# A change to a kernel

A Trainium2 kernel in Tile. Each change is traced through the code before it is run; then its result is given, and at the end why.

## The inputs

From the reference program:

~~~python
D_MODEL = 1024
BATCH = 1
SEQ = 512
DEPTH = 1
CHUNK = 64
HEAD_DIM = 64
N_HEADS_SB = 4
N_HEADS_CH = 8
CONV_CH = 256
CONV_WIDTH = 3
N_PREV_CHUNKS = 8
BAND = (N_PREV_CHUNKS + 1) * CHUNK
REL_CLIP = 128
Q_BLOCK = 128
D_SB = N_HEADS_SB * HEAD_DIM
D_CH = N_HEADS_CH * HEAD_DIM
D_MIX = D_SB + D_CH + CONV_CH
D_IN = 3 * D_SB + 3 * D_CH + 3 * CONV_CH
N_OUT_GROUPS = D_MIX // HEAD_DIM
D_FF = ((8 * D_MODEL // 3 + 255) // 256) * 256
EPS = 1e-6
CONV_CH_2 = D_MODEL
CONV_WIDTH_2 = 31
N_Q_HEADS = 16
N_KV_HEADS = 2
GROUP = N_Q_HEADS // N_KV_HEADS
ATTN_W = N_Q_HEADS * HEAD_DIM
KV_W = N_KV_HEADS * HEAD_DIM
WINDOW = 128
BLOCK = 128
ROPE_THETA = 10000.0
PEER_HEADS = 8
N_KEYS = 128
N_EXPERTS = N_KEYS * N_KEYS
PEER_DKEY = 256
PEER_DHALF = PEER_DKEY // 2
PEER_TOPK = 16
PEER_CHUNK = 128
IN_COLS = 2 * CONV_CH_2 + ATTN_W + 2 * KV_W + 2 * D_MODEL
NEG = -1e30
_drawn_inputs = setup_inputs
def setup_inputs(seed=0):
    out = dict(first_inputs(seed))
    for name, value in second_inputs(seed + 1).items():
        if name != "x":
            out[name + "_2"] = value
    return out
def setup_inputs(seed=0):
    import zlib
    import numpy as np
    out = dict(_drawn_inputs(seed))
    spreads = {}
    factors = {'q_norm_w': 4.404,
     'k_norm_w': 5.506,
     'out_norm_w': 3.567,
     'ffn_norm_w': 4.873,
     'norm1_g_2': 8.0,
     'b_in_2': 8.0,
     'conv_b_2': 64.0,
     'conv_ln_g_2': 64.0,
     'conv_ln_b_2': 64.0,
     'attn_sinks_2': 200.0,
     'norm2_g_2': 64.0,
     'final_g_2': 23.037}
    for name, (base, spread) in spreads.items():
        noise = np.random.default_rng([zlib.crc32(name.encode()), seed]).standard_normal(out[name].shape)
        drawn = base * np.exp(spread * noise) if base else spread * noise
        out[name] = __import__('jax').numpy.asarray(drawn.astype(out[name].dtype))
    for name, factor in factors.items():
        out[name] = (out[name] * factor).astype(out[name].dtype)
    return out
~~~

## The kernel

This version passes the check below. Parts that the changes do not touch are left out, as marked.

~~~python
import math
from itertools import chain
from contextlib import ExitStack
import numpy as np
import concourse.bass as bass
import concourse.tile as tile
from concourse import mybir
F32 = mybir.dt.float32
F32R = mybir.dt.float32r
BF16 = mybir.dt.bfloat16
I32 = mybir.dt.int32
U32 = mybir.dt.uint32
AF = mybir.ActivationFunctionType
ALU = mybir.AluOpType
AX = mybir.AxisListType
PSUM = bass.MemoryType.PSUM
DRAM = bass.MemoryType.DRAM
P = 128
T = 512
D = 1024
KT = 8
NB = 4
EPS = 1e-6
# ... lines 24 to 29 stand in the diff
VORD = list(range(NOCT - 1, NOCT - 1 - NRES, -1)) + list(range(NOCT - NRES))
PAR = {}
_n = 0
for _name, _w in (("attn_norm", 8), ("out_norm", 8), ("ffn_norm", 8), ("qn", 1), ("kn", 1), ("cw1", 6),
                  ("norm1", 8), ("b_in", 42), ("cw2", 248), ("cb2", 8), ("ln_g", 8), ("ln_b", 8),
                  ("norm2", 8), ("final", 8), ("inv", 1), ("sinks", 16), ("bv", 128), ("rbc", 8)):
# ... lines 36 to 38 left out
U_GLU = 24 + 8 + 66
NU_BASE = U_GLU + 42 + 24 + 16
class Merge:
    def __init__(self, **width):
        self.t = 0.0
        self.width = width
        self.active = []
        self.queue = {k: [] for k in width}
    def spawn(self, lane, gen):
        self.queue[lane].append(gen)
        self.fill(lane)
    def fill(self, lane):
        while self.queue[lane] and sum(e[2] == lane for e in self.active) < self.width[lane]:
            self.active.append([self.t, self.queue[lane].pop(0), lane])
    def side(self, lanes=None):
        s = min((e for e in self.active if lanes is None or e[2] in lanes), key=lambda e: e[0])
        self.t = max(self.t, s[0])
        try:
            cost, gap = next(s[1])
        except StopIteration:
            self.active.remove(s)
            self.fill(s[2])
            return
        self.t += cost
        s[0] = self.t + gap
    def drain(self, lanes):
        while any(e[2] in lanes for e in self.active):
            self.side()
    def run(self, gen):
        out = []
        def top():
            out.append((yield from gen))
        for cost in top():
            if isinstance(cost, tuple):
                self.drain(cost)
                continue
            self.t += cost
            while self.active and min(e[0] for e in self.active) <= self.t:
                self.side()
        return out[0]
def body(tc, a, upto=None, auto=False):
    nc = tc.nc
    V, S, G, PE = nc.vector, nc.scalar, nc.gpsimd, nc.tensor
    with ExitStack() as ctx:
        if not auto:
            ctx.enter_context(tc.manual_schedule())
        def mkpool(stack, name, **k):
# ... lines 86 to 99 stand in the diff
        ones = cst.tile([P, P], F32, name="ones")
        V.memset(ones, 1.0)
        nones = cst.tile([P, P], F32, name="nones")
        V.memset(nones, -1.0)
        half = cst.tile([P, 64], F32, name="half")
        V.memset(half, -0.5)
        ident = cst.tile([P, P], F32, name="ident")
        G.affine_select(ident, ones, pattern=[[1, P]], base=0, channel_multiplier=-1,
                        compare_op=ALU.is_equal, fill=0.0)
        ntri = cst.tile([P, P], F32, name="ntri")
        G.affine_select(ntri, nones, pattern=[[-1, P]], base=0, channel_multiplier=1,
                        compare_op=ALU.is_ge, fill=0.0)
        AHEAD = 2
# ... lines 113 to 119 stand in the diff
            i -= NU_BASE
            return (a["u"], i // 2) if i < 128 else (a["v"], (i - 128) // 2)
        def feed(upto_unit):
            upto_unit = min(upto_unit, NU)
            while st["split"] < upto_unit:
                i = st["split"]
                while st["dma"] < min(i + 3, NU):
# ... lines 127 to 133 stand in the diff
                lo = wp.tile([P, D], F32R, tag="wlo", name=f"w{i}l", bufs=3)
                S.activation(hi, r, AF.Copy)
                lo_plan.get(i, V).tensor_tensor(lo, r, hi.bitcast(F32), ALU.subtract)
                parts[i] = (hi, lo)
                st["split"] += 1
# ... lines 139 to 152 left out
        def mm3(out, lh, ll, rh, rl, first, last):
            PE.matmul(out, lh, rl, start=first, stop=False)
            PE.matmul(out, ll, rh, start=False, stop=False)
            PE.matmul(out, lh, rh, start=False, stop=last)
        ph = ExitStack()
# ... lines 158 to 170 stand in the diff
            for k in range(n):
                lh, ll = prod()
                mm3(o, lh, ll, hs[k][0], hs[k][1], k == 0, k == n - 1)
                yield 0.65
            return o
        def split(src, name, scale=None, lo_eng=V):
            h, l = t2(name + "h", F32R), t2(name + "l", F32R)
            if scale is None:
                S.activation(h, src, AF.Copy)
                lo_eng.tensor_tensor(l, src, h.bitcast(F32), ALU.subtract)
            else:
# ... lines 182 to 227 stand in the diff
            V.tensor_scalar(s_[:, 1], s_[:, 0], 1.0 / 64, EPS, ALU.mult, ALU.add)
            G.tensor_tensor(s_[:, 2], s_[:, 1], half[:, :NB], ALU.pow)
            V.tensor_tensor(yg, yg, s_[:, 2][:, :, None].to_broadcast([P, NB, 64]), ALU.mult)
        def y_transpose(k):
            pt = psd(f"yT{k}")
# ... lines 233 to 235 left out
        Q = {}
        def sb_head(h):
# ... lines 238 to 241 left out
            for kb in (3, 2, 1, 0):
# ... lines 243 to 247 left out
                ab = t2(f"ab{h}{kb}")
# ... lines 249 to 281 left out
                y_transpose(h // 2)
            yield 2.1, 0
# ... lines 284 to 293 stand in the diff
                far = nk - near
                sc = psd(f"sc{h}{qb}")
                PE.matmul(sc[:, :nk], q[rows, qb * P:(qb + 1) * P], k[rows, :nk], start=True, stop=True)
                s = t2(f"s{h}{qb}")
                rq = qkr[:, 0, h, qb:qb + 1]
# ... lines 299 to 305 stand in the diff
                pt = psd(f"pt{h}{qb}")
                for kb in range(qb + 1):
                    PE.transpose(pt[:, kb * P:(kb + 1) * P], s[:, kb * P:(kb + 1) * P], ident)
                pT = t2(f"pT{h}{qb}")
                if qb % 2:
                    S.activation(pT[:, :nk], pt[:, :nk], AF.Copy)
# ... lines 312 to 327 left out
        def conv_side(c, ac):
            pt = psd(f"cvt{c}")
            for b in range(NB):
                PE.transpose(pt[:, b * P:(b + 1) * P], ac[:, b * P:(b + 1) * P], ident)
            V.tensor_copy(y_tok[6 + c], pt.rearrange("p (b d) -> p b d", b=NB))
            group_norm(12 + 2 * c)
            group_norm(13 + 2 * c)
# ... lines 335 to 348 stand in the diff
        def v_proj(ncol, name, hs):
            per = D // ncol
            outs = [pmm(f"{name}{b}") for b in range(NB)]
            for k in range(KT):
# ... lines 353 to 356 left out
                for b in range(NB):
                    ts = slice(b * P, (b + 1) * P)
# ... lines 359 to 365 stand in the diff
            tmp = wk.tile([P, NB, 2], F32, tag="qkv", name=f"qkv{s}{i}", bufs=2)
            V.tensor_scalar(tmp, s_[:, :8].rearrange("p (b e) -> p b e", b=NB), 1.0 / 64, EPS, ALU.mult, ALU.add)
            G.tensor_tensor(qkr[:, s, 2 * i:2 * i + 2, :].rearrange("p e b -> p b e"), tmp,
                            half[:, :8].rearrange("p (b e) -> p b e", b=NB), ALU.pow)
            if s == 0:
                V.tensor_scalar(qkr[:, 0, 2 * i:2 * i + 2], qkr[:, 0, 2 * i:2 * i + 2], 0.125, None, ALU.mult)
            yield 0.4, 4.0
            if s == 1:
                rb = psd(f"krb{i}")
                for b in range(NB):
                    for e in range(2):
                        PE.matmul(rb[e * 64:(e + 1) * 64, b * P:(b + 1) * P],
                                  qkr[:, 1, 2 * i + e, b:b + 1].to_broadcast([P, 64]), ident,
                                  start=True, stop=True)
                V.tensor_tensor(kb_t[i], kb_t[i], rb, ALU.mult)
                yield 1.7, 0
        def block1():
# ... lines 383 to 410 stand in the diff
            gs = []
            for i in range(6):
# ... lines 413 to 419 stand in the diff
                hc, ac = t2(f"hc{c}"), t2(f"ac{c}")
                V.tensor_tensor(hc, o, gs[2 + c], ALU.mult)
                V.tensor_scalar(ac, hc, pc("cw1", 4 + c), None, ALU.mult)
                for s in (1, 2):
                    V.scalar_tensor_tensor(ac[:, s:], hc[:, :T - s], pc("cw1", 4 - 2 * s + c), ac[:, s:],
# ... lines 425 to 463 stand in the diff
            nc.scalar.dma_start(pi_, a["pos"].to_broadcast([P, T]))
            ang, kf = t2("ang"), t2("kf")
            V.tensor_copy(ang, pi_)
            V.tensor_scalar(ang, ang, pc("inv"), None, ALU.mult)
            V.tensor_scalar(kf, ang, 1.0 / (2 * math.pi), 12582912.0, ALU.mult, ALU.add)
# ... lines 469 to 477 left out
            S.activation(cos_t, ang, AF.Sin, scale=-1.0, bias=hpi)
            yield 0, 0
        preload("silu_and_others")
        mg.spawn("at", rope_tables())
        acc = run(ffn())
# ... lines 483 to 498 stand in the diff
            if c == 0:
                V.memset(blk, NEG)
            elif c % 2 == 0:
                G.affine_select(blk, zb, pattern=[[1, P]], base=0, channel_multiplier=-1,
                                compare_op=ALU.is_gt, fill=NEG)
# ... lines 504 to 514 stand in the diff
            E, e = (G, "g") if i in CVG else (V, "v")
            acc = t2(f"cy{i}")
            w = lambda j: pc("cw2", i * 31 + j)
            E.tensor_scalar(acc, u, w(30), pc("cb2", i), ALU.mult, ALU.add)
# ... lines 519 to 535 left out
        def layer_norm():
            V.tensor_tensor(s1["v"], s1["v"], s1["g"], ALU.add)
            yield 0, 1.0
            mu = psd("mu")
            PE.matmul(mu, onesd, s1["v"], start=True, stop=True)
            yield 0.9, 0.5
            acc = None
            for i in range(KT):
# ... lines 544 to 553 stand in the diff
            s1.clear()
            cys.clear()
        kt2, v2, q2 = [], [], [None] * KT
        def rope(t, name, put):
            rot = psd(name + "rot")
# ... lines 559 to 567 left out
        def swa(i):
            q, k = q2[i], kt2[0]
            oq = t2(f"oq{i}")
            for n, (pr, e) in enumerate(((0, 0), (0, 1), (1, 0), (1, 1))):
                rows = slice(e * 64, e * 64 + 64)
                head = 2 * i + e
                sc = psd(f"w{i}{n}")
                sv = sc.rearrange("p (b k) -> p b k", b=2)
                PE.matmul(sc, identb, band[:, pr], start=True, stop=False, skip_group_check=True)
                for b in range(2):
                    qb = 2 * pr + b
# ... lines 579 to 585 stand in the diff
                V.tensor_tensor(m[:, 2], m[:, 1], sink, ALU.subtract)
                S.activation(m[:, 3], m[:, 2], AF.Exp)
                s = t2(f"p{i}{n}")
                for b in range(2):
                    S.activation(s[:, b * 256:b * 256 + 256], sv[:, b], AF.Exp, scale=0.125, bias=m[:, 1, b:b + 1],
# ... lines 591 to 605 left out
                for b in range(2):
                    qb = 2 * pr + b
# ... lines 608 to 617 left out
            for b in range(NB):
                PE.transpose(pt[:, b * P:(b + 1) * P], oq[:, b * P:(b + 1) * P], ident)
            os_[i] = split(pt, f"os{i}")
            q2[i] = None
            yield 0.9, 0
# ... lines 623 to 646 stand in the diff
            ga = []
# ... lines 648 to 658 stand in the diff
                V.tensor_tensor(ga[i], ga[i], o, ALU.mult)
            os_.clear()
            yield ("ln",)
            ms = []
            for i in range(KT):
# ... lines 664 to 684 stand in the diff
        ap = mkpool(peer, "ap")
# ... lines 686 to 703 stand in the diff
            V.max(vals[:, 0:8], x)
            V.max_index(idx[:, 0:8], vals[:, 0:8], x)
            V.match_replace(x, vals[:, 0:8], x, -3.0e38)
# ... lines 707 to 717 stand in the diff
                yield 0.9, 0.6
                for b in range(NB):
# ... lines 720 to 732 stand in the diff
            V.tensor_copy(ab[:, 0], pos[:, 1])
# ... lines 734 to 746 stand in the diff
            V.reciprocal(best[:, 2, :, 1], best[:, 2, :, 0])
            V.tensor_tensor(IJG[:, :, 2, h * 16:(h + 1) * 16], best[:, 1],
                            best[:, 2, :, 1:2].to_broadcast([P, NB, 16]), ALU.mult)
            yield 0, 1.0
        g_dr = dr.tile([NOCT, P, NTC, 8, TC], F32, name="g_dr")
        a_dr = [dr.tile([P, 8, T], F32, name=f"a_dr{o}") for o in range(NOCT - NRES)]
        def gates():
            for b in range(NB):
# ... lines 755 to 769 left out
                nxt = hots(0)
                for t0 in range(0, P, 4):
                    o0, o1 = nxt
                    if t0 + 4 < P:
                        nxt = hots(t0 + 4)
# ... lines 775 to 781 left out
                    if t0 % TC == TC - 4:
                        n = (b * P + t0) // TC
                        nc.gpsimd.dma_start(g_dr[:, :, n].rearrange("o i j t -> i o j t"),
                                            stage.rearrange("p (o j) t -> p o j t", o=NOCT))
                    yield 0.86, 0.8
# ... lines 787 to 801 stand in the diff
                    r = yield from linear(h2, f"u{o}{j}")
                    S.activation(ao[:, j], r, AF.Gelu)
                if o < NOCT - NRES:
                    nc.scalar.dma_start(a_dr[o], ao)
# ... lines 806 to 809 left out
        h2.clear()
        ph.close()
        ph = ExitStack()
        ctx.enter_context(ph)
        wk = mkpool(ph, "wk3")
# ... lines 815 to 828 stand in the diff
                                ao[:, j].rearrange("p (c t) -> p c t", c=NTC), go[:, :, j, :], ALU.mult)
                wh, wl = split(w, f"wv{o}{j}")
                vh, vl = unit()
                first, last = n == 0 and j == 0, n == NOCT - 1 and j == 7
                for m in range(KT):
                    ms_ = slice(m * P, (m + 1) * P)
                    mm3(acc8[m], vh[:, ms_], vl[:, ms_], wh, wl, first, last)
        sq = None
# ... lines 837 to 849 stand in the diff
    return list(w.reshape(K // P, P, M // P, P).transpose(2, 0, 1, 3).reshape(-1, 8, P, P)
# ... lines 851 to 859 left out
def layout(inp):
# ... lines 861 to 869 left out
    ga, up = units_of(f["w_gate"][0]), units_of(f["w_up"][0])
# ... lines 871 to 901 left out
    rb = f["rel_bias"][0]
# ... lines 903 to 920 left out
    return dict(
# ... lines 922 to 924 left out
        sk=f["peer_sub_keys_2"][0].reshape(16, P, P).transpose(2, 0, 1).reshape(P, 2048),
        pos=f["positions_2"].reshape(1, T),
# ... lines 927 to 942 left out
~~~

## The check

Each version is built for the chip and then run in the instruction-level simulator with its race detector on. The run must end, and the outputs must be finite and agree with the reference within bounds. A version can fail by a data race, a semaphore race, a deadlock, NaN or inf, wrong values, a read of memory that it has not written, or a refusal by the build. The simulator fills memory that was never written with NaN and refuses most reads of bytes that still belong to an earlier tile. Tile gives a tile its slot at its first write; tiles of one tag take their slots in the order in which the code first writes them, while other ready work may be reordered; a deadlock over slots is found when the kernel is built.

## Change 1, to the kernel above

~~~diff
--- before.py
+++ after.py
@@ -24,6 +24,7 @@
 NEG = -1e30
 NFF = 22
 NOCT = 16
+LANES = 4
 TC = 16
 NTC = T // TC
 NRES = 2
@@ -86,14 +87,14 @@
             return stack.enter_context(tc.tile_pool(name=name, bufs=1, **k))
         cst = mkpool(ctx, "cst")
         wp = mkpool(ctx, "wp")
+        hx = mkpool(ctx, "hx")
         dr = mkpool(ctx, "dr", space=DRAM)
         preload = lambda i: nc.scalar.preload_act_table_set(i)
         xT = cst.tile([P, KT, T], F32, name="xT")
         x_in = a["x_t"].rearrange("p (k t) -> p k t", k=KT)
-        for i in range(2):
-            nc.sync.dma_start(xT[:, 4 * i:4 * i + 4], x_in[:, 4 * i:4 * i + 4])
         par = cst.tile([P, NPAR], F32, name="par")
         nc.scalar.dma_start(par, a["par"])
+        nc.sync.dma_start(xT[:, 0:2], x_in[:, 0:2])
         def pc(name, i=0, n=1):
             c = PAR[name][0] + i
             return par[:, c:c + n]
@@ -113,7 +114,7 @@
         NU = NU_BASE + 256
         st = dict(dma=0, split=0, use=0)
         raws, parts = {}, {}
-        lo_plan = {}
+        lo_plan = {NU_BASE + i: G for i in range(128)}
         def src(i):
             if i < NU_BASE:
                 return a["w"], i // 2
@@ -127,7 +128,13 @@
                     j = st["dma"]
                     t, n = src(j)
                     raws[j // 2] = wp.tile([P, 2, D], F32, tag="raw", name=f"raw{j}", bufs=2)
-                    nc.sync.dma_start(raws[j // 2], t[n].rearrange("p (u c) -> p u c", u=2))
+                    pr_ = t[n].rearrange("p (u c) -> p u c", u=2)
+                    if j == 0:
+                        for e in range(2):
+                            nc.sync.dma_start(raws[0][:, e], pr_[:, e])
+                            nc.sync.dma_start(xT[:, 2 + 3 * e:5 + 3 * e], x_in[:, 2 + 3 * e:5 + 3 * e])
+                    else:
+                        nc.sync.dma_start(raws[j // 2], pr_)
                     st["dma"] += 2
                 r = raws[i // 2][:, i % 2, :]
                 hi = wp.tile([P, D], F32R, tag="whi", name=f"w{i}h", bufs=3)
@@ -158,13 +165,12 @@
         ctx.enter_context(ph)
         wk = mkpool(ph, "wk")
         psm = mkpool(ph, "psm", space=PSUM)
-        NT2 = 64
+        NT2 = 48
         def t2(name, dt=F32):
             return wk.tile([P, T], dt, tag="t2", name=name, bufs=NT2)
         def pmm(name):
-            return psm.tile([P, T], F32, tag="mm", name=name, bufs=4)
-        def psd(name):
-            return psm.tile([P, T], F32, tag="sd", name=name, bufs=4)
+            return psm.tile([P, T], F32, tag="ps", name=name, bufs=8)
+        psd = pmm
         def linear(hs, name):
             o = pmm(name)
             n = len(hs)
@@ -182,46 +188,45 @@
                 S.activation(h, src, AF.Copy, scale=scale)
                 lo_eng.scalar_tensor_tensor(l, src, scale, h.bitcast(F32), ALU.mult, ALU.subtract)
             return h, l
-        def sumsq(acc, xk, k, name):
+        def sumsq(acc, xk, k, name, E=V):
             if k == 0:
                 acc = t2(name + "acc")
                 S.activation(acc, xk, AF.Square)
             else:
                 sq = t2(f"{name}sq{k}")
                 S.activation(sq, xk, AF.Square)
-                V.tensor_tensor(acc, acc, sq, ALU.add)
+                E.tensor_tensor(acc, acc, sq, ALU.add)
             return acc
-        def rms_from(acc, name, mean=1.0 / D):
+        def rms_steps(acc, name, out, gap=0.0):
+            yield 0, gap
             s_ = psd(name + "st")
             for b in range(NB):
                 PE.matmul(s_[:, b:b + 1], acc[:, b * P:(b + 1) * P], ones[:, 0:1], start=True, stop=True)
-            v = wk.tile([P, NB], F32, tag="st4", name=name + "v", bufs=4)
-            V.tensor_scalar(v, s_[:, :NB], mean, EPS, ALU.mult, ALU.add)
-            r = wk.tile([P, NB], F32, tag="st4", name=name + "r", bufs=4)
-            G.tensor_tensor(r, v, half[:, :NB], ALU.pow)
+            v = hx.tile([P, 2, NB], F32, tag="r4", name=name + "v", bufs=2)
+            V.tensor_scalar(v[:, 0], s_[:, :NB], 1.0 / D, EPS, ALU.mult, ALU.add)
+            G.tensor_tensor(v[:, 1], v[:, 0], half[:, :NB], ALU.pow)
+            yield 0.3, 1.6
             rb = psd(name + "rb")
             for b in range(NB):
-                PE.transpose(rb[:, b * P:(b + 1) * P], r[:, b:b + 1].to_broadcast([P, P]), ident)
-            return rb
-        def norm_split(acc, wname, name):
-            if acc is None:
-                for k in range(KT):
-                    acc = sumsq(acc, xT[:, k, :], k, name)
-            rb = rms_from(acc, name)
-            hs = []
-            for k in range(KT):
-                t = t2(f"{name}n{k}")
-                V.scalar_tensor_tensor(t, xT[:, k, :], pc(wname, k), rb, ALU.mult, ALU.mult)
-                hs.append(split(t, f"{name}h{k}", lo_eng=(V, G)[k % 2]))
-            return hs
+                PE.transpose(rb[:, b * P:(b + 1) * P], v[:, 1, b:b + 1].to_broadcast([P, P]), ident)
+            r = hx.tile([P, T], F32, tag="rt", name=name + "r", bufs=2)
+            S.activation(r, rb, AF.Copy)
+            out[:] = [v[:, 1], r]
+            yield 0.9, 0.6
+        def norm_in(k, wname):
+            h = hx.tile([P, T], F32R, tag=f"h{k}", name=f"{wname}h{k}")
+            l = hx.tile([P, T], F32R, tag=f"l{k}", name=f"{wname}l{k}")
+            S.activation(h, xT[:, k, :], AF.Copy, scale=pc(wname, k))
+            V.scalar_tensor_tensor(l, xT[:, k, :], pc(wname, k), h.bitcast(F32), ALU.mult, ALU.subtract)
+            return h, l
         preload("natural_log_exp_and_others")
-        mg = Merge(at=2, ln=1, cv=1, cg=1, oh=1)
+        mg = Merge(at=LANES, ln=1, cv=1, cg=1, ls=1, oh=1)
         run = mg.run
         y_tok = [t2(f"y{k}").rearrange("p (b d) -> p b d", b=NB) for k in range(KT)]
         ys = [None] * KT
         def group_norm(g):
             yg = y_tok[g // 2][:, :, (g % 2) * 64:(g % 2) * 64 + 64]
-            sq = wk.tile([P, NB, 64], F32, tag="gsq", name=f"gsq{g}", bufs=2)
+            sq = wk.tile([P, NB, 64], F32, tag="gsq", name=f"gsq{g}", bufs=1)
             S.activation(sq, yg, AF.Square)
             s_ = wk.tile([P, 3, NB], F32, tag="gst", name=f"gst{g}", bufs=4)
             V.tensor_reduce(s_[:, 0], sq, axis=AX.X, op=ALU.add)
@@ -284,10 +289,10 @@
         def ch_head(h):
             q, k = qb_t[h // 2], kb_t[h // 2]
             rows = slice((h % 2) * 64, (h % 2) * 64 + 64)
-            tb = wk.tile([P, 256], F32, tag="tb", name=f"tb{h}", bufs=2)
+            tb = wk.tile([P, 256], F32, tag="tb", name=f"tb{h}", bufs=5)
             nc.scalar.dma_start(tb, a["tb"][h])
             G.memset(tb[0:64, 192:256], NEG)
-            sm = wk.tile([P, 2, NB], F32, tag="sm", name=f"sm{h}", bufs=3)
+            sm = wk.tile([P, 2, NB], F32, tag="sm", name=f"sm{h}", bufs=5)
             for qb in range(NB):
                 nk = (qb + 1) * P
                 near = min(nk, 256)
@@ -299,7 +304,7 @@
                 V.scalar_tensor_tensor(s[:, far:nk], sc[:, far:nk], rq, tb[:, 256 - near:], ALU.mult, ALU.add)
                 if far:
                     S.activation(s[:, :far], sc[:, :far], AF.Identity, scale=rq, bias=pc("rbc", h))
-                m = wk.tile([P, 1], F32, tag="m", name=f"m{h}{qb}", bufs=4)
+                m = wk.tile([P, 1], F32, tag="m", name=f"m{h}{qb}", bufs=8)
                 V.tensor_reduce(m, s[:, :nk], axis=AX.X, op=ALU.max, negate=True)
                 S.activation(s[:, :nk], s[:, :nk], AF.Exp, bias=m, accum_out=sm[:, 0, qb:qb + 1])
                 yield nk * 0.00167, 1.8 + nk * 0.002
@@ -335,14 +340,19 @@
             yield 0.9, 5.0
             y_transpose(6 + c)
             yield 0.9, 0
-        feed(2)
-        hs = norm_split(None, "attn_norm", "n1")
+        feed(1)
+        hs, acc = [], None
+        for k in range(KT):
+            hs.append(norm_in(k, "attn_norm"))
+            acc = sumsq(acc, xT[:, k, :], k, "n1", G)
+        rr = []
+        mg.spawn("ln", rms_steps(acc, "n1", rr, 4.0))
         va = [t2(f"va{i}").rearrange("p (b c) -> p b c", b=2) for i in range(2)]
         qb_t, kb_t, vb = [], [], []
-        qkr = cst.tile([P, 2, 8, NB], F32, name="qkr")
+        qkr = wk.tile([P, 2, 8, NB], F32, name="qkr")
         qkw = cst.tile([P, 1], F32, name="qkw")
         V.tensor_tensor(qkw, pc("qn"), pc("kn"), ALU.mult)
-        bsel = cst.tile([P, 2], F32, name="bsel")
+        bsel = wk.tile([P, 2], F32, name="bsel")
         V.memset(bsel, 0.0)
         V.memset(bsel[0:64, 0:1], 1.0)
         V.memset(bsel[64:128, 1:2], 1.0)
@@ -359,7 +369,8 @@
                     mm3(outs[b][:, :ncol], hs[k][0][:, ts], hs[k][1][:, ts], rh, rl, k == 0, k == KT - 1)
                 yield 12 * max(ncol / 512 * 0.2155, 0.056)
             return outs
-        def qk_stat(s, i, o, sq):
+        def qk_stat(s, i, sq):
+            yield 0, 1.5
             s_ = psd(f"qkst{s}{i}")
             for b in range(NB):
                 PE.matmul(s_[:, 2 * b:2 * b + 2], sq[:, b * P:(b + 1) * P], bsel, start=True, stop=True)
@@ -383,28 +394,28 @@
             nonlocal hs
             for i, n in enumerate(("qa0", "qa1", "ka0", "ka1")):
                 o = yield from linear(hs, n)
+                if i == 0:
+                    yield ("ln",)
                 Q[n] = t2(n)
-                S.activation(Q[n], o, AF.Copy, scale=0.125 if i < 2 else 1.0)
+                V.scalar_tensor_tensor(Q[n], o, 0.125 if i < 2 else 1.0, rr[1], ALU.mult, ALU.mult)
             for b, o in enumerate((yield from v_proj(256, "va", hs))):
-                S.activation(va[b // 2][:, b % 2, :], o[:, :256], AF.Copy)
+                S.activation(va[b // 2][:, b % 2, :], o[:, :256], AF.Copy, scale=rr[0][:, b:b + 1])
             for h in range(4):
                 mg.spawn("at", sb_head(h))
             for s in range(2):
                 for i in range(4):
                     o = yield from linear(hs, f"qkb{s}{i}")
+                    t = t2(f"qk{s}{i}")
+                    V.tensor_tensor(t, o, rr[1], ALU.mult)
                     sq = t2(f"qksq{s}{i}")
-                    S.activation(sq, o, AF.Square)
-                    t = t2(f"qk{s}{i}")
+                    S.activation(sq, t, AF.Square)
                     if s == 0:
-                        V.tensor_scalar(t, o, qkw, None, ALU.mult)
-                        qb_t.append(t)
-                    else:
-                        V.tensor_copy(t, o)
-                        kb_t.append(t)
-                    mg.spawn("at", qk_stat(s, i, o, sq))
+                        S.activation(t, t, AF.Copy, scale=qkw)
+                    (qb_t, kb_t)[s].append(t)
+                    mg.spawn("ln", qk_stat(s, i, sq))
             for b, o in enumerate((yield from v_proj(512, "vb", hs))):
                 t = t2(f"vb{b}")
-                S.activation(t, o, AF.Copy)
+                S.activation(t, o, AF.Copy, scale=rr[0][:, b:b + 1])
                 vb.append(t)
             for h in range(8):
                 mg.spawn("at", ch_head(h))
@@ -413,7 +424,9 @@
                 o = yield from linear(hs, f"g{i}")
                 if i < 4:
                     t = t2(f"gbc{i}")
-                    S.activation(t, o, AF.Copy)
+                    V.tensor_tensor(t, o, rr[1], ALU.mult)
+                    if i >= 2:
+                        G.tensor_tensor(t, t, rr[1], ALU.mult)
                     gs.append(t)
                     continue
                 c = i - 4
@@ -425,39 +438,45 @@
                                            ALU.mult, ALU.add)
                 V.tensor_tensor(ac, ac, gs[c], ALU.mult)
                 mg.spawn("at", conv_side(c, ac))
-            yield ("at",)
+            yield ("at", "ln")
             hs = None
-            acc = yield from residual(ys, "wo")
+            acc = yield from residual(ys, "wo", "ffn_norm", fs)
             ys[:] = [None] * KT
             return acc
-        def residual(hs, name):
+        def residual(hs, name, wname, nxt):
             acc = None
             for m in range(KT):
                 o = yield from linear(hs, f"{name}{m}")
                 V.tensor_tensor(xT[:, m, :], xT[:, m, :], o, ALU.add)
+                nxt.append(norm_in(m, wname))
                 acc = sumsq(acc, xT[:, m, :], m, name)
             return acc
         def dump(ts):
             for k in range(KT):
                 nc.sync.dma_start(a["dbg"].rearrange("p (k t) -> p k t", k=KT)[:, k], ts[k])
+        fs = []
         acc = run(block1())
         if upto == "x1":
             return dump([xT[:, k] for k in range(KT)])
-        fs = norm_split(acc, "ffn_norm", "n2")
-        hid = []
+        mg.spawn("ln", rms_steps(acc, "n2", rr, 2.0))
+        hid, ns = [], []
         def ffn():
             for i in range(NFF):
                 og = yield from linear(fs, f"gate{i}")
+                if i == 0:
+                    yield ("ln",)
                 ou = yield from linear(fs, f"up{i}")
-                g_ = t2(f"sg{i}")
-                S.activation(g_, og, AF.Silu)
-                V.tensor_tensor(g_, g_, ou, ALU.mult)
+                g_, u_ = t2(f"sg{i}"), t2(f"su{i}")
+                V.tensor_tensor(g_, og, rr[1], ALU.mult)
+                S.activation(g_, g_, AF.Silu)
+                V.tensor_tensor(u_, ou, rr[1], ALU.mult)
+                V.tensor_tensor(g_, g_, u_, ALU.mult)
                 hid.append(split(g_, f"hid{i}", lo_eng=G))
             fs.clear()
-            return (yield from residual(hid, "down"))
-        cos_t = cst.tile([P, T], F32, name="cos_t")
-        sin_t = cst.tile([P, T], F32, name="sin_t")
-        hpi = cst.tile([P, 1], F32, name="hpi")
+            return (yield from residual(hid, "down", "norm1", ns))
+        cos_t = wk.tile([P, T], F32, name="cos_t")
+        sin_t = wk.tile([P, T], F32, name="sin_t")
+        hpi = wk.tile([P, 1], F32, name="hpi")
         V.memset(hpi, math.pi / 2)
         def rope_tables():
             pi_ = wk.tile([P, T], I32, tag="t2", name="posi", bufs=NT2)
@@ -483,16 +502,16 @@
         hid.clear()
         if upto == "x2":
             return dump([xT[:, k] for k in range(KT)])
-        perm = cst.tile([P, P], F32, name="perm")
+        perm = wk.tile([P, P], F32, name="perm")
         V.memset(perm, 0.0)
         for g in range(2):
             c = 64 * g
             V.tensor_scalar(perm[:, c:c + 32], ident[:, c + 32:c + 64], -1.0, None, ALU.mult)
             V.tensor_copy(perm[:, c + 32:c + 64], ident[:, c:c + 32])
-        identb = cst.tile([P, P], BF16, name="identb")
+        identb = wk.tile([P, P], BF16, name="identb")
         V.tensor_copy(identb, ident)
-        band = cst.tile([P, 2, 4 * P], BF16, name="band")
-        zb = cst.tile([P, P], BF16, name="zb")
+        band = wk.tile([P, 2, 4 * P], BF16, name="band")
+        zb = wk.tile([P, P], BF16, name="zb")
         V.memset(zb, 0.0)
         for c in range(8):
             blk = band[:, c // 4, (c % 4) * P:(c % 4 + 1) * P]
@@ -504,11 +523,11 @@
             else:
                 G.affine_select(blk, zb, pattern=[[-1, P]], base=0, channel_multiplier=1,
                                 compare_op=ALU.is_ge, fill=NEG)
-        nsk = cst.tile([P, 16], F32, name="nsk")
+        nsk = wk.tile([P, 16], F32, name="nsk")
         V.tensor_scalar(nsk, pc("sinks", 0, 16), -1.0, None, ALU.mult)
-        onesd = cst.tile([P, P], F32, name="onesd")
+        onesd = wk.tile([P, P], F32, name="onesd")
         V.memset(onesd, 1.0 / D)
-        ns = norm_split(acc, "norm1", "n3")
+        mg.spawn("ln", rms_steps(acc, "n3", rr, 2.0))
         cys, s1 = [None] * KT, {}
         CVG = (3, 6)
         def conv31(i, u):
@@ -544,10 +563,10 @@
                 V.tensor_tensor(cys[i], cys[i], mu, ALU.subtract)
                 acc = sumsq(acc, cys[i], i, "ln")
                 yield 0, 0.8
-            rb = rms_from(acc, "ln")
-            yield 1.2, 1.0
+            lr = []
+            yield from rms_steps(acc, "ln", lr, 0.5)
             for i in range(KT):
-                V.scalar_tensor_tensor(cys[i], cys[i], pc("ln_g", i), rb, ALU.mult, ALU.mult)
+                V.scalar_tensor_tensor(cys[i], cys[i], pc("ln_g", i), lr[1], ALU.mult, ALU.mult)
                 S.activation(cys[i], cys[i], AF.Silu, bias=pc("ln_b", i))
                 cs.append(split(cys[i], f"cs{i}", lo_eng=(V, G)[i % 2]))
                 yield 0, 1.2
@@ -579,7 +598,7 @@
                     k0 = max(qb - 1, 0) * P
                     PE.matmul(sv[:, b, (P if qb == 0 else 0):], q[rows, qb * P:(qb + 1) * P],
                               k[rows, k0:(qb + 1) * P], start=False, stop=True, skip_group_check=True)
-                m = wk.tile([P, 6, 2], F32, tag="m2", name=f"m2{i}{n}", bufs=4)
+                m = wk.tile([P, 6, 2], F32, tag="m2", name=f"m2{i}{n}", bufs=8)
                 sink = nsk[:, head:head + 1].to_broadcast([P, 2])
                 V.tensor_reduce(m[:, 0], sv, axis=AX.X, op=ALU.max, negate=True)
                 V.scalar_tensor_tensor(m[:, 1], m[:, 0], 0.125, sink, ALU.mult, ALU.min)
@@ -623,24 +642,31 @@
         def block2():
             for i in range(KT):
                 ov = yield from linear(ns, f"val{i}")
+                if i == 0:
+                    yield ("ln",)
+                u = t2(f"u{i}")
+                V.tensor_tensor(u, ov, rr[1], ALU.mult)
                 og = yield from linear(ns, f"gl{i}")
                 sg = t2(f"sgl{i}")
-                S.activation(sg, og, AF.Sigmoid, bias=pc("b_in", 8 + i))
-                u = t2(f"u{i}")
-                V.scalar_tensor_tensor(u, ov, pc("b_in", i), sg, ALU.add, ALU.mult)
+                V.tensor_tensor(sg, og, rr[1], ALU.mult)
+                S.activation(sg, sg, AF.Sigmoid, bias=pc("b_in", 8 + i))
+                V.scalar_tensor_tensor(u, u, pc("b_in", i), sg, ALU.add, ALU.mult)
                 mg.spawn("cg" if i in CVG else "cv", conv31(i, u))
             o = yield from linear(ns, "k2")
             kr = t2("kr")
-            S.activation(kr, o, AF.Identity, bias=pc("b_in", 24))
+            V.tensor_tensor(kr, o, rr[1], ALU.mult)
+            S.activation(kr, kr, AF.Identity, bias=pc("b_in", 24))
             mg.spawn("at", rope(kr, "k2", kt2.append))
             vt = t2("v2")
             for b, o in enumerate((yield from v_proj(128, "v2", ns))):
-                V.tensor_tensor(vt[:, b * P:(b + 1) * P], o[:, :P], pc("bv", 0, P), ALU.add)
+                V.scalar_tensor_tensor(vt[:, b * P:(b + 1) * P], o[:, :P], rr[0][:, b:b + 1], pc("bv", 0, P),
+                                       ALU.mult, ALU.add)
                 v2.append(vt[:, b * P:(b + 1) * P])
             for i in range(KT):
                 o = yield from linear(ns, f"q2{i}")
                 t = t2(f"qr{i}")
-                S.activation(t, o, AF.Identity, bias=pc("b_in", 16 + i))
+                V.tensor_tensor(t, o, rr[1], ALU.mult)
+                S.activation(t, t, AF.Identity, bias=pc("b_in", 16 + i))
                 def put(r, i=i):
                     q2[i] = r
                 mg.spawn("at", chain(rope(t, f"q2{i}", put), swa(i)))
@@ -648,11 +674,11 @@
             for i in range(KT):
                 o = yield from linear(ns, f"ga{i}")
                 t = t2(f"ga{i}")
-                S.activation(t, o, AF.Identity, bias=pc("b_in", 34 + i))
+                V.tensor_tensor(t, o, rr[1], ALU.mult)
                 ga.append(t)
             yield ("cv", "cg", "at")
             for i in range(KT):
-                S.activation(ga[i], ga[i], AF.Sigmoid)
+                S.activation(ga[i], ga[i], AF.Sigmoid, bias=pc("b_in", 34 + i))
             mg.spawn("ln", layer_norm())
             for i in range(KT):
                 o = yield from linear(os_, f"ao{i}")
@@ -664,21 +690,22 @@
                 og = yield from linear(ns, f"gc{i}")
                 oc = yield from linear(cs, f"co{i}")
                 t = t2(f"gc{i}")
-                S.activation(t, og, AF.Sigmoid, bias=pc("b_in", 26 + i))
+                V.tensor_tensor(t, og, rr[1], ALU.mult)
+                S.activation(t, t, AF.Sigmoid, bias=pc("b_in", 26 + i))
                 V.tensor_tensor(t, t, oc, ALU.mult)
                 V.tensor_tensor(t, t, ga[i], ALU.add)
                 ga[i] = None
                 ms.append(split(t, f"ms{i}"))
             ns.clear()
             cs.clear()
-            return (yield from residual(ms, "wo2"))
+            return (yield from residual(ms, "wo2", "norm2", hp))
+        hp = []
         acc = run(block2())
         if upto == "x3":
             return dump([xT[:, k] for k in range(KT)])
-        rb = rms_from(acc, "n4")
-        rn = cst.tile([P, T], F32, name="rn")
-        V.tensor_copy(rn, rb)
-        acc = rb = cos_t = sin_t = None
+        for _ in rms_steps(acc, "n4", rr):
+            pass
+        acc = cos_t = sin_t = None
         ph.close()
         peer = ExitStack()
         ctx.enter_context(peer)
@@ -686,18 +713,19 @@
         ph = ExitStack()
         wk = mkpool(ph, "wk2")
         psm = mkpool(ph, "psm2", space=PSUM)
-        NT2 = 28
-        h2 = []
-        for k in range(KT):
-            t = t2(f"h2n{k}")
-            V.scalar_tensor_tensor(t, xT[:, k, :], pc("norm2", k), rn, ALU.mult, ALU.mult)
-            h2.append(split(t, f"h2{k}", lo_eng=(V, G)[k % 2]))
-        sk = wk.tile([P, 16, P], F32, name="sk")
-        nc.scalar.dma_start(sk, a["sk"].rearrange("p (l n) -> p l n", l=16))
+        NT2 = 17
+        h2, hn = [], []
+        def norm2():
+            for k in range(KT):
+                t = t2(f"h2n{k}")
+                S.activation(t, xT[:, k, :], AF.Copy, scale=pc("norm2", k))
+                G.tensor_tensor(t, t, rr[1], ALU.mult)
+                hn.append(t)
+                yield 0, 3.0
         iota = wk.tile([P, P], F32, name="iota")
         G.iota(iota, pattern=[[1, P]], base=0, channel_multiplier=0, allow_small_or_imprecise_dtypes=True)
-        stop_ = wk.tile([P, 2, NB, 16], F32, name="stop0"), wk.tile([P, 2, NB, 16], F32, name="stop1")
-        itop_ = wk.tile([P, 2, NB, 16], F32, name="itop0"), wk.tile([P, 2, NB, 16], F32, name="itop1")
+        stop_ = [wk.tile([P, 2, NB, 16], F32, name=f"stop{h}") for h in range(8)]
+        itop_ = [wk.tile([P, 2, NB, 16], F32, name=f"itop{h}") for h in range(8)]
         iu = wk.tile([P, NB, 16], U32, name="iu")
         IJG = wk.tile([P, NB, 3, P], F32, name="IJG")
         def top16(vals, idx, x, n):
@@ -707,11 +735,14 @@
             V.max(vals[:, 8:16], x)
             V.max_index(idx[:, 8:16], vals[:, 8:16], x)
         def head_lists(h, qs):
-            so, io = stop_[h % 2], itop_[h % 2]
+            so, io = stop_[h], itop_[h]
+            sk = wk.tile([P, 2, P], F32, tag="sk", name=f"skeys{h}", bufs=2)
+            nc.sync.dma_start(sk, a["sk"].rearrange("p (l n) -> p l n", l=16)[:, 2 * h:2 * h + 2])
+            yield 0, 3.0
             for c in range(2):
                 s_ = psd(f"sk{h}{c}")
                 for b in range(NB):
-                    PE.matmul(s_[:, b * P:(b + 1) * P], qs[c][:, b * P:(b + 1) * P], sk[:, 2 * h + c, :],
+                    PE.matmul(s_[:, b * P:(b + 1) * P], qs[c][:, b * P:(b + 1) * P], sk[:, c, :],
                               start=True, stop=True)
                 sc = t2(f"skc{h}{c}")
                 S.activation(sc, s_, AF.Copy)
@@ -720,13 +751,16 @@
                     top16(so[:, c, b], iu[:, b], sc[:, b * P:(b + 1) * P], P)
                 V.tensor_copy(io[:, c], iu)
                 yield 0, 4.0
-            ca = wk.tile([P, NB, 16, 16], F32, tag="ca", name=f"ca{h}", bufs=1)
-            V.tensor_tensor(ca, so[:, 0][:, :, :, None].to_broadcast([P, NB, 16, 16]),
-                            so[:, 1][:, :, None, :].to_broadcast([P, NB, 16, 16]), ALU.add)
+        def head_best(h):
+            so, io = stop_[h], itop_[h]
             best = wk.tile([P, 3, NB, 16], F32, tag="best", name=f"best{h}", bufs=2)
             pos = wk.tile([P, 2, NB, 16], U32, tag="pos", name=f"pos{h}", bufs=2)
             for b in range(NB):
-                top16(best[:, 0, b], pos[:, 0, b], ca[:, b].rearrange("p i j -> p (i j)"), 256)
+                if b % 2 == 0:
+                    ca = t2(f"ca{h}{b}").rearrange("p (b i j) -> p b i j", b=2, i=16)
+                    V.tensor_tensor(ca, so[:, 0, b:b + 2][:, :, :, None].to_broadcast([P, 2, 16, 16]),
+                                    so[:, 1, b:b + 2][:, :, None, :].to_broadcast([P, 2, 16, 16]), ALU.add)
+                top16(best[:, 0, b], pos[:, 0, b], ca[:, b % 2].rearrange("p i j -> p (i j)"), 256)
                 yield 0, 2.0
             ab = wk.tile([P, 2, NB, 16], F32, tag="pab", name=f"pab{h}", bufs=2)
             V.tensor_scalar(pos[:, 1], pos[:, 0], 4, None, ALU.logical_shift_right)
@@ -734,13 +768,13 @@
             V.tensor_scalar(pos[:, 1], pos[:, 0], 15, None, ALU.bitwise_and)
             V.tensor_copy(ab[:, 1], pos[:, 1])
             for c in range(2):
-                eq = wk.tile([P, NB, 16, 16], F32, tag="eq", name=f"eq{h}{c}", bufs=1)
-                E = V
-                E.tensor_tensor(eq, ab[:, c][:, :, :, None].to_broadcast([P, NB, 16, 16]),
-                                iota[:, None, None, 0:16].to_broadcast([P, NB, 16, 16]), ALU.is_equal)
-                E.tensor_tensor(eq, eq, io[:, c][:, :, None, :].to_broadcast([P, NB, 16, 16]), ALU.mult)
-                V.tensor_reduce(IJG[:, :, c, h * 16:(h + 1) * 16], eq, axis=AX.X, op=ALU.add)
-                yield 0, 3.4
+                for b in (0, 2):
+                    eq = t2(f"eq{h}{c}{b}").rearrange("p (b i j) -> p b i j", b=2, i=16)
+                    V.tensor_tensor(eq, ab[:, c, b:b + 2][:, :, :, None].to_broadcast([P, 2, 16, 16]),
+                                    iota[:, None, None, 0:16].to_broadcast([P, 2, 16, 16]), ALU.is_equal)
+                    V.tensor_tensor(eq, eq, io[:, c, b:b + 2][:, :, None, :].to_broadcast([P, 2, 16, 16]), ALU.mult)
+                    V.tensor_reduce(IJG[:, b:b + 2, c, h * 16:(h + 1) * 16], eq, axis=AX.X, op=ALU.add)
+                    yield 0, 1.9
             V.tensor_tensor(best[:, 1], best[:, 0], best[:, 0, :, 0:1].to_broadcast([P, NB, 16]), ALU.subtract)
             S.activation(best[:, 1], best[:, 1], AF.Exp)
             V.tensor_reduce(best[:, 2, :, 0], best[:, 1], axis=AX.X, op=ALU.add)
@@ -787,15 +821,27 @@
             yield 0, 0
         aocts = {}
         def peer_u():
+            mg.spawn("ln", norm2())
             for h in range(8):
                 qs = []
                 for c in range(2):
-                    o = yield from linear(h2, f"pq{h}{c}")
+                    o = yield from linear(hp, f"pq{h}{c}")
                     t = t2(f"pqs{h}{c}")
-                    S.activation(t, o, AF.Copy)
+                    V.tensor_tensor(t, o, rr[1], ALU.mult)
                     qs.append(t)
-                mg.spawn("oh", head_lists(h, qs))
+                mg.spawn("ls", head_lists(h, qs))
+            yield ("ln", "ls")
+            for h in range(8):
+                mg.spawn("oh", head_best(h))
             mg.spawn("oh", gates())
+            hp.clear()
+            for k in range(KT):
+                h = hx.tile([P, T], F32R, tag=f"h{k}", name=f"h2h{k}")
+                l = hx.tile([P, T], F32R, tag=f"l{k}", name=f"h2l{k}")
+                S.activation(h, hn[k], AF.Copy)
+                (V, G)[k % 2].tensor_tensor(l, hn[k], h.bitcast(F32), ALU.subtract)
+                h2.append((h, l))
+            hn.clear()
             for o in range(NOCT):
                 ao = ap.tile([P, 8, T], F32, tag="aoct", name=f"aoct{o}", bufs=2)
                 for j in range(8):
@@ -815,14 +861,22 @@
         psm = mkpool(ph, "psm3", space=PSUM)
         NT2 = 12
         acc8 = [psm.tile([P, T], F32, tag="acc", name=f"acc{m}", bufs=8) for m in range(KT)]
-        for n, o in enumerate(VORD):
-            if o in aocts:
-                ao = aocts.pop(o)
-            else:
+        octs = {}
+        def fetch(n):
+            if n >= NOCT:
+                return
+            o = VORD[n]
+            ao = aocts.pop(o, None)
+            if ao is None:
                 ao = ap.tile([P, 8, T], F32, tag="aoct", name=f"aocv{o}", bufs=2)
                 nc.sync.dma_start(ao, a_dr[o])
             go = wk.tile([P, NTC, 8, TC], F32, tag="goct", name=f"goct{o}", bufs=2)
             nc.sync.dma_start(go, g_dr[o])
+            octs[n] = ao, go
+        fetch(0)
+        for n, o in enumerate(VORD):
+            fetch(n + 1)
+            ao, go = octs.pop(n)
             for j in range(8):
                 w = t2(f"wv{o}{j}")
                 V.tensor_tensor(w.rearrange("p (c t) -> p c t", c=NTC),
@@ -837,13 +891,13 @@
         for m in range(KT):
             V.tensor_tensor(xT[:, m, :], xT[:, m, :], acc8[m], ALU.add)
             sq = sumsq(sq, xT[:, m, :], m, "fin")
-        def psd(name):
-            return psm.tile([P, T], F32, tag="acc", name=name, bufs=8)
         acc8 = None
-        rb = rms_from(sq, "fin")
+        psd = pmm = lambda name: psm.tile([P, T], F32, tag="acc", name=name, bufs=8)
+        for _ in rms_steps(sq, "fin", rr):
+            pass
         out = a["out"].rearrange("p (k t) -> p k t", k=KT)
         for m in range(KT):
-            V.scalar_tensor_tensor(xT[:, m, :], xT[:, m, :], pc("final", m), rb, ALU.mult, ALU.mult)
+            V.scalar_tensor_tensor(xT[:, m, :], xT[:, m, :], pc("final", m), rr[1], ALU.mult, ALU.mult)
             nc.sync.dma_start(out[:, m], xT[:, m, :])
 def units_of(w):
     K, M = w.shape
~~~

### Trace

1. Hunks in order.
 - `LANES = 4`. New pool `hx`. `xT` loads split 2+3+3.
 - `lo_plan` sends 128 units' low halves to GpSimd. `feed` interleaves the first `raw` with `xT`.
 - `NT2` 64 to 48. PSUM tags `mm`/`sd` become `ps`, 8 bufs.
 - `rms_from`/`norm_split` become `rms_steps` (hx `r4`, `rt`) and `norm_in` (hx `h{k}`, `l{k}`).
 - `gsq`, `tb`, `sm`, `m`, `m2` counts change. `qk_stat` moves to lane `ln`.
 - `rr[1]` or `rr[0]` now scales after projection. `cst` constants move to `wk`.
 - Phase 2: `NT2` 17, per-head `sk`, eight `stop`/`itop`, `head_lists` split from `head_best`. Phase 3: `fetch` ahead. Tail: `psd = pmm = lambda`.

2. Are all of `xT`'s columns written before reading? First DMA: `xT[:, 0:2]`. In `feed(1)`, j=0 gives e=0 columns 2:5 and e=1 columns 5:8. All eight are written before `norm_in(0)`. Both halves of `raws[0]` are written too; j=2 takes the `else`. Closed.

3. Does each normalised value carry the scale exactly once? `norm_in` builds x·w without r.
 - `Q` takes `0.125, rr[1]`. `va`/`vb` take `rr[0][:, b:b + 1]`, token on partition, which matches `v[:, 1]`.
 - Conv gates: `gs[0..1]` get r once. `gs[2..3]` get it on V and again on G, because the raw `o` in `hc = o * gs[2 + c]` carries none: o·r·g·r. That is right.
 - FFN: gate and up each take r. Block 2: `u`, `sg`, `kr`, `vt`, `qr`, `ga`, `gc` each take it once, before the bias; `ga`'s bias moves into the Sigmoid.
 - Peer: `pqs` is `hp`·r, while `hn` is x·w·r and `h2` splits that.
 No factor is lost or doubled.

4. Is `rr` filled before `rr[1]` is indexed? n1, n2 and n3 are spawned on `ln`, and each consumer does `yield ("ln",)` after the first linear and before the first read. n4 and fin run through `for _ in rms_steps(...)`. `layer_norm` uses `yield from` with `lr`. Filled in every case.

5. Slots of `rt` and `r4`, two each. n1 in slot 0, n2 in 1; n3 needs n1, which `out[:]` replaced at n2. `lr` needs n2, replaced at n3. n4 needs `lr`, finished with layer_norm. fin needs n3, replaced at n4. Each prior reader stands earlier in code order. No cycle.

6. `h{k}`/`l{k}` have one slot each. `norm_in(0, "ffn_norm")` is traced inside `residual(ys, "wo")`, after the last linear over `hs`. `down` follows `fs.clear()` and the last up linear; `wo2` follows the last `gc`; `h2` follows all `pq` linears. No old tile is read after its successor's first write.

7. Can a `ch_head` be traced before the `qk_stat` that scales `kb_t` and fills `qkr`? Formerly both shared the FIFO `at`; now they do not. A stat occupies 1.5+0.4+4.0 = 5.9, or 7.6 for s=1. The main line spends 8·0.65 = 5.2 per linear, and side costs raise the same `t` (0.4, then 1.7), so its period is 5.6 to 7.3. The lag is roughly 0.3 per stat, about 2.4 after eight, plus the last stat's own 7.6: near 10. Before `mg.spawn("at", ch_head(h))` stands `v_proj(512)`, 8·12·0.2155 = 20.7. All eight stats are traced by then, and sb_head costs only advance `t` further. The order holds by arithmetic, not by a drain.

8. `t2` at 48. `hs`, `fs` and `ns`, 16 tiles each, left `t2`; 64-16 = 48. FFN: 22 pairs = 44, then `acc` and `sq`: 46. Early `sg`, `su` and the rope tables meet few `hid`. Last trip: 42 + 2 + 2 = 46. During `layer_norm`: `os_` 16, `ga` 8, `cs` up to 16 as `cys` fall out of use: about 40 at the end. Were tiles held until Python drops them, the old count would be ns 16 + os 16 + ga 8 + cs 16 + cys 8 = 64 plus `k2`, `v2` and `acc`, above 64; last-access release fits the passing version. The attention lanes' own temporaries are partly left out.

9. PSUM tag `ps`, 8 bufs = 8 banks; the Trainium skill gives 8 banks of 2 KiB, so it fits exactly. `v_proj` holds four across yields, `linear` one. In `ch_head`, `sc` is last read before its yield. Whether a lane holds an accumulator across a yield lies in lines left out. Printed lines show no ninth holder.

10. Phase-1 SBUF, bytes.
 - cst: 16384 + par 523·4 = 2092 + ones, nones, ident, ntri 2048 + half 256 + qkw 32 = 20812.
 - wp: 16384 + 12288 + 12288 = 40960. hx: 16·2048 + 4096 + 64 = 36928.
 - wk: t2 98304, gsq 1024, gst 256, tb 5120, sm 160, m 256, qkv 64, qkr 256, bsel 32, cos/sin 4096, hpi 32, perm 512, identb 256, band 2048, zb 256, nsk 64, onesd 512, m2 512 = 113760.
 Total 212460. The Trainium skill gives about 208 KiB usable, 212992. Against that rough figure 532 bytes remain for tags in left-out lines. It fits on the printed lines, narrowly.

11. Phase-2 `t2`, 17. `hn` takes 8 until the drain. Main per head is 10.4 + 1.8 = 12.2; `head_lists` takes 3.0 + 2·5.5 = 14, so it falls behind by about one head over eight. Active head 2 + `sc` 1, queued 2, being made 2: 7; with 8, 15. A second queued head makes 17. `ca` and `eq` come after the `("ln", "ls")` drain. `iu` stays serial in `ls`; `head_best(h)` reads the per-head `stop_[h]`. Enough slots.

12. Phase 3. `VORD` begins 15, 14, both resident. n=1 fetches octant 13 into the `aoct` slot of 15, whose reads ended at n=0. `goct` n+1 takes the slot of n-1. n=15 returns at once. Every reuse follows its readers.

13. Operands. New GpSimd instructions (`lo_plan`, `sumsq` with G, `gs`, `norm2`) touch SBUF only. Each new VectorE instruction has one PSUM input plus SBUF `rr[1]`, within the one-PSUM-input limit of the Trainium skill's PSUM page. `psd` and `pmm` look `psm` up late, so `psm`, `psm2` and `psm3` resolve correctly; the tail rebinds both names.

14. Weighing: no fault is established. The riskiest new access is `ch_head`'s read of `qkr` and `kb_t` without a lane drain, closed by the 20.7 units of `v_proj(512, "vb", hs)`. Residual risks are the narrow SBUF margin and slots of the four lanes, both partly in unprinted lines. The forecast is a pass, with a build refusal or slot deadlock as the alternatives.

Verdict before the run: it passes the check (chance of passing: 70 in 100).

### Result

The version passed the check.

## Why change 1 passed

A near version deadlocked:

~~~text
DeadlockException: Deadlock detected!
Tile raw24_1919 (needed by I-1920, InstDMACopy from kernel.py::137) is waiting for a slot of tag 'raw' of pool 'wp' (bufs=2); all of that tag's slots are held by raw20_1183, raw22_1268.
Tile tb2_1299 (needed by I-1300, InstDMACopy from kernel.py::293) is waiting for a slot of tag 'tb' of pool 'wk' (bufs=2); all of that tag's slots are held by tb0_1277, tb1_1288.
If the tiles on a line above must be live at the same time, raise bufs= for their tag or give some of them another tag.
  line 988, in kernel: with tile.TileContext(nc) as tc:
~~~

From that version to this one (the hunks that bear on the fault; 15 others are left out):

~~~diff
--- before.py
+++ after.py
@@ -290,8 +290,8 @@
             q, k = qb_t[h // 2], kb_t[h // 2]
             rows = slice((h % 2) * 64, (h % 2) * 64 + 64)
-            tb = wk.tile([P, 256], F32, tag="tb", name=f"tb{h}", bufs=2)
+            tb = wk.tile([P, 256], F32, tag="tb", name=f"tb{h}", bufs=5)
             nc.scalar.dma_start(tb, a["tb"][h])
             G.memset(tb[0:64, 192:256], NEG)
-            sm = wk.tile([P, 2, NB], F32, tag="sm", name=f"sm{h}", bufs=3)
+            sm = wk.tile([P, 2, NB], F32, tag="sm", name=f"sm{h}", bufs=5)
             for qb in range(NB):
                 nk = (qb + 1) * P
~~~

The easiest break is `tb`. The change widens lane `at` to `LANES`, 4, so four `ch_head` generators are in progress together. Each writes its `tb` at its start and reads it in every trip, up to `qb` 3: `V.scalar_tensor_tensor(s[:, far:nk], sc[:, far:nk], rq, tb[:, 256 - near:], ...)`. So heads 0 to 3 need four `tb` slots at once; `bufs=5` gives them. A fifth head starts only after one of the four ends, so its slot is freed by reads already traced.

The near version has `bufs=2` on that line. Its message names the pair exactly: `tb2_1299` waits while `tb0_1277` and `tb1_1288` hold both slots. Head 0's last read of `tb0` is traced after head 2's first write and after head 2's own `tb` read on the same VectorE stream, so release waits on the waiter. `raw24_1919`, held up by `raw20_1183` and `raw22_1268`, is likely only a consequence: those units' readers stand on the blocked engines.

`sm` has a similar lifetime, from its first `accum_out` at least to the one of `qb` 3, so its old 3 slots would likely have blocked a fourth head (not run). The rule, that under `tc.manual_schedule()` a tag needs as many slots as are live in code order when the read that would free a slot stands behind the waiting work, comes from the message, from first-write slot order and from the fixed order on each engine; with the old lane width, `at=2`, two `tb` slots sufficed.

On a chip. No chip run of this version is shown, and a pass in the simulator leaves that open.

The trace in hindsight. The outcome was reached without the deciding test: no step follows how long `tb` or `sm` stays live; step 1 only says that their counts change, and step 10 only adds up their bytes.

Step 9, "Whether a lane holds an accumulator across a yield lies in lines left out": the printed `layer_norm` holds `mu` across yields, from its `PE.matmul` to the last `V.tensor_tensor(cys[i], cys[i], mu, ALU.subtract)`.
Step 10, "532 bytes remain": `par`'s 2092 bytes pad to 2112, as smaller tiles were padded, so the total is 212480, and of about 212,800 usable a little over 300 remain.
Step 12, "n=1 fetches octant 13": `VORD` is 15, 14, then 0 to 13, so `fetch(2)` takes octant 0.
Step 13, "Each new VectorE instruction has one PSUM input plus SBUF `rr[1]`": false for `V.tensor_tensor(g_, g_, u_, ALU.mult)`, which has none.

Steps 8, 9, 10 and 11 rested partly on left-out lines; the pass settles their slot, bank and space doubts for the build. Step 7's order held too.

To carry over. When a change raises the number of generators interleaved in one lane, count for each tag whose tile lives across a yield the instances live at once, and check that `bufs` covers them.
